# A change to a kernel

A Trainium2 kernel in raw Bass. Each change is traced through the code before it is run; then its result is given, and at the end why.

## The inputs

From the reference program:

~~~python
D_MODEL = 2048
BATCH = 1
SEQ = 512
DEPTH = 1
MEM_LEN = 256
MIX_W = D_MODEL
LRU_W = MIX_W // 4
LRU_BLOCKS = 4
LRU_CONV = 4
LRU_C = 8.0
ML_W = 3 * MIX_W // 8
ML_HEADS = 4
ML_DH = ML_W // ML_HEADS
ML_QKV_BLOCK = 4
ML_CONV = 4
ML_CHUNK = 128
MO_W = MIX_W - LRU_W - ML_W
MO_HEADS = 6
MO_DH = MO_W // MO_HEADS
MOBA_BLOCK = 256
MOBA_TOPK = 3
MOBA_Q_CHUNK = 16
XA_HEADS = 4
XA_DH = 128
XA_W = XA_HEADS * XA_DH
RMS_EPS = 1e-6
LN_EPS = 1e-5
NEG_INF = -1e30
SPLIT_SIZES = (LRU_W, LRU_W, ML_W, ML_W, ML_W, ML_HEADS, ML_HEADS, MO_W, MO_W, MO_W, MO_W)
IN_COLS = sum(SPLIT_SIZES)
SPLIT_POINTS = tuple(int(v) for v in np.cumsum(SPLIT_SIZES)[:-1])
N_MEM = 256
EPS = 1e-6
NEG = -1e30
POOL_WINDOWS = (2, 4, 8, 16)
POOL_GROUPS = 4
POOL_GW = D_MODEL // 8
POOL_W = POOL_GROUPS * POOL_GW
SWA_CONFIGS = ((128, 1), (512, 4), (2048, 16))
SWA_GROUPS = 3
SWA_HPG = 4
SWA_HEADS = SWA_GROUPS * SWA_HPG
HEAD_DIM = 128
SWA_QKV = SWA_HEADS * HEAD_DIM
BLK = 128
GLA_HEADS = 4
def setup_inputs(seed=0):
    out = dict(first_inputs(seed))
    for name, value in second_inputs(seed + 1).items():
        if name != "x":
            out[name + "_2"] = value
    return out
def setup_inputs(seed=0):
    import zlib
    import numpy as np
    out = dict(_drawn_inputs(seed))
    spreads = {}
    factors = {'lru_ba': 8.0,
     'lru_bx': 8.0,
     'ml_conv_b': 3.846,
     'ml_bi': 8.0,
     'ml_norm_g': 5.972,
     'xa_norm_g': 8.0,
     'mem_norm_g': 8.0,
     'g_mem_2': 8.0,
     'pool_scale_2': 21.849,
     'w_alpha_2': 4.757,
     'b_alpha_2': 8.0,
     'g_gla_2': 8.0,
     'w_br_swa_2': 3.183}
    for name, (base, spread) in spreads.items():
        noise = np.random.default_rng([zlib.crc32(name.encode()), seed]).standard_normal(out[name].shape)
        drawn = base * np.exp(spread * noise) if base else spread * noise
        out[name] = jnp.asarray(drawn.astype(out[name].dtype))
    for name, factor in factors.items():
        out[name] = (out[name] * factor).astype(out[name].dtype)
    return out
~~~

## The kernel

This version passes the check below. Parts that the changes do not touch are left out, as marked.

~~~python
from contextlib import ExitStack
import concourse.bass as bass
from concourse import mybir
ALU = mybir.AluOpType
ACT = mybir.ActivationFunctionType
AX = mybir.AxisListType.X
F32 = mybir.dt.float32
F32R = mybir.dt.float32r
U32 = mybir.dt.uint32
P = 128
T = 512
NT = T // P
D = 2048
KT = D // P
M = 256
# ... lines 16 to 28 left out
MO_HEADS, XA_HEADS, SWA_GROUPS, SWA_HPG, MEM_HEADS = 6, 4, 3, 4, 4
# ... lines 30 to 36 left out
M_REGION = 44480
# ... lines 38 to 47 left out
PARAM = {}
# ... lines 49 to 59 left out
NPARAM = _c
CAUSAL = [(0, t + 1) for t in range(NT)]
WINDOW = [(max(t - 1, 0), min(t + 1, 2)) for t in range(NT)]
FULL = [(0, 2)] * NT
SWA_COLS = (0, 896, 1408, 1920)
# ... lines 65 to 71 stand in the diff
        assert len(set(self.names)) == len(self.names)
    def value(self, name, task=0):
        return task * len(self.names) + self.names.index(name) + 1
class Chain:
    def __init__(self, eng, sem):
        self.eng, self.sem, self.base, self.n = eng, sem, 0, 0
# ... lines 78 to 81 left out
    def inc(self, ins):
        ins.then_inc(self.sem, 1)
        self.n += 1
    def enter(self, i, per):
        self.before = self.base + self.n
# ... lines 87 to 90 left out
def build(nc, a, out, stop=None):
    with ExitStack() as ctx:
        base = (nc.sbuf_base + 63) // 64 * 64
        place = [base]
        def take(size):
            at = place[0]
            place[0] += (size + 63) // 64 * 64
            return at
        def at(name, shape, offset, dt=F32):
            return nc.alloc_sbuf_tensor_at(name, shape, dt, offset=offset)
# ... lines 101 to 105 left out
        class Region:
            def __init__(self, *stretches):
                self.stretches = [list(s) for s in stretches]
            def __call__(self, name, shape, dt=F32):
                n = 4
                for d in shape[1:]:
                    n *= d
                n = (n + 63) // 64 * 64
                for s in self.stretches:
                    if s[0] + n <= s[1]:
                        s[0] += n
                        return at(name, shape, s[0] - n, dt)
                raise ValueError(f"no room for {name}: {n} in {self.stretches}")
# ... lines 119 to 123 left out
        m_at = take(M_REGION)
        m_end = m_at + M_REGION
# ... lines 126 to 129 left out
        k1, v1 = at("k1", [P, 4, M], kv1_at), at("v1", [P, 4, 2, P], kv1_at + 4096)
# ... lines 131 to 148 left out
        S = [psum(f"s{i}") for i in range(4)]
        TB = [psum("t0"), psum("t1")]
        def sem(name):
            return ctx.enter_context(nc.semaphore(name))
# ... lines 153 to 157 left out
        ht_ready, yh_ready = sem("ht_ready"), sem("yh_ready")
# ... lines 159 to 169 left out
        def wait(eng, ev, name, task=0):
# ... lines 171 to 186 left out
        l_xc, l_tr, l_ti, l_t, l_rd, l_q, l_a, l_s, l_h, l_tz, l_sz = [
            lru(f"l_{n}", [P, T]) for n in "xc tr ti t rd q a s h tz sz".split()]
        ml = Region((m_at, m_at + 27648), (m_at + 32768, m_end))
        mb = Region((m_at + 27648, m_at + 32768))
# ... lines 191 to 193 left out
        m_e = [at("m_e0", [P, 1280], xy_at + 10 * 2048), ml("m_e1", [P, 1280])]
# ... lines 195 to 198 left out
        m_wd, m_bdmask = at("m_wd", [P, 3, 6, 4], xy_at + 7 * 2048), at("m_bdmask", [P, P], xy_at + 8 * 2048)
        mr = Region((xy_at + 10 * 2048, xy_at + 16 * 2048))
        r_ig, r_f, r_b, r_r = [mr(f"r_{n}", [P, T]) for n in "ig f b r".split()]
        m_g, m_gc = mr("m_g", [P, T]), mr("m_gc", [P, NT, P])
        m_vc = m_uc
        mo = Region((m_at, m_end))
        a_v, a_q, a_k, a_vt, a_z = [mo(f"a_{n}", [P, T]) for n in "v q k vt z".split()]
        a_l, a_pt = mo("a_l", [P, 1280]), mo("a_pt", [P, 1280])
        a_st = mo("a_st", [P, 12])
        a_strip = mo("a_strip", [P, T])
# ... lines 209 to 217 stand in the diff
        gf_row = at("gf_row", [P, D], m_at)
        lr_at = m_at + 7 * 2048
        lr_raw, lr_w = at("lr_raw", [P, KT, 16], lr_at), at("lr_w", [P, KT * 32 + 96], lr_at + 1024, F32R)
        x3u = at("x3u", [P, NT, T], lr_at + 4096 + 64)
        n_diag = at("n_diag", [P, NT, P], o_at)
        g_vt = at("g_vt", [P, NT, GLA_HEADS * GLA_DV], xy_at)
        gl = Region((kv1_at, kv1_at + 8192), (m_at + 32768, m_end), (xy_at + 16384, xy_at + 32768))
        g_kkt, g_at, g_mask = [gl(f"g_{n}", [P, NT, P]) for n in "kkt at mask".split()]
# ... lines 226 to 229 left out
        g_o = at("g_o", [P, NT, GLA_DV], gl.stretches[2][0])
        g_kt, g_kk, g_x, g_b, g_e, g_y, g_qt = [gl(f"g_{n}", [P, T]) for n in "kt kk x b e y qt".split()]
# ... lines 232 to 234 left out
        mg = Region((m_at + 32768, m_end))
        e_th, e_tmp = [mg("e_th0", [P, T]), mg("e_th1", [P, T])], mg("e_tmp", [P, T])
        yh = at("yh", [P, 8, T], m_at, F32R)
        yl = at("yl", [P, 8, T], m_at + 16384, F32R)
        y_f = at("y_f", [P, 8, T], m_at + 16384)
        sw = Region((m_at + 8192, m_at + 16384), (m_at + 24576, m_end), (kv1_at, kv1_at + 8192))
# ... lines 241 to 257 left out
        mm = Region((m_at + 32768, m_end), (kv1_at, kv1_at + 8192))
        c_q, c_z0, c_z1 = [mm(f"c_{n}", [P, T]) for n in "q z0 z1".split()]
        c_z = [c_z0, c_z1]
        c_st = mm("c_st", [P, 12])
        c_l = at("c_l", [P, 1024], kv1_at)
        c_pt = at("c_pt", [P, 1024], kv1_at + 4096)
        x3t = at("x3t", [P, NT, D], m_at)
        g_row = at("g_row", [P, D], m_at + 32768)
        y_tok = at("y_tok", [P, NT, D], xy_at)
# ... lines 267 to 269 left out
        x_r = small[:, 38:42]
        HT_X, HT_Y, HT_X1, HT_U, HT_H2, HT_MERGED = range(0, 6 * KT, KT)
        Z_X1 = 1
        YH_XA, YH_GLA, YH_SWA, YH_MEM, YH_POOL, YH_END = 0, 4, 12, 16, 20, 28
        A_MO, A_XA, A_MEM = 0, 6, 10
        def ready(n):
            return not isinstance(n, int) or n > 0
        def classes(t):
            return t.rearrange("p (i c b) -> p b c i", c=4, b=4)
        def need(eng, s, n):
            if ready(n):
# ... lines 281 to 288 stand in the diff
        par_pe, par_dve = sem("par_pe"), sem("par_dve")
        mem_t = [sem("mem_t0"), sem("mem_t1")]
        mem_hi, mem_ready = sem("mem_hi"), [sem("mem_ready0"), sem("mem_ready1")]
        in_ss, in_root, in_rec, in_diag, r_rows, r_mem_kept = [sem(f"in_{n}") for n in "ss root rec diag rows mem_kept".split()]
# ... lines 293 to 296 left out
        mlg_in, mlg_hi, mlg_ready, mlg_done = [sem(f"mlg_{n}") for n in "in hi ready done".split()]
        mlg_pe, mlg_act, mlg_dve = events("mlg_pe", "gates g"), events("mlg_act", "ln rows gc"), \
            events("mlg_dve", "rows")
        ml_pe = events("ml_pe", "qk0 v0 qk1 v1 qk2 la0 lb0 v2 o0 la1 o1 sa0 sb0 sc0 lb1 num0 o2 sa1 sb1 sc1 num1 "
                       "y0 y1 y2")
        ml_act = events("ml_act", "th0 q0 th1 vt0 q1 th2 vt1 q2 o0 f0 d0 vt2 o1 f1 d1 o2 z0 z1 root z2")
        ml_dve = events("ml_dve", "uc0 k0 v0 uc1 k1 v1 uc2 k2 v2 ot0 ot1 ea0 eb0 ec0 h0 ot2 ea1 eb1 ec1 h1 hn y")
        gla_pe = events("gla_pe", "kk at kv o ot")
        gla_wh, gla_zp, gla_ln, gla_bc, gla_ex = [sem(f"gla_{n}") for n in "wh zp ln bc ex".split()]
        gla_act = events("gla_act", "z0 z1 sq root hi0 hi1")
        gla_kkt_done, gla_qt = sem("gla_kkt_done"), sem("gla_qt")
        gla_dve = events("gla_dve", "kt kk at st o")
        gla_yd = events("gla_yd", "y0 y1")
        lr_in, lr_hi, lr_ready, glr_done, glr_kept = [sem(n) for n in "lr_in lr_hi lr_ready glr_done glr_kept".split()]
        gv_done, gv_act, gv_dve = sem("gv_done"), sem("gv_act"), sem("gv_dve")
        gf_in, x2_t, x2_sq, x2_sq3 = [sem(n) for n in "gf_in x2_t x2_sq x2_sq3".split()]
        x3_kept, x3_out, x2_ms, x2_root = [sem(n) for n in "x3_kept x3_out x2_ms x2_root".split()]
        h2_diag, r_pe, r_kept = [sem(n) for n in "h2_diag r_pe r_kept".split()]
# ... lines 315 to 323 left out
        yh_f, yh_hi = [sem(n) for n in "yh_f yh_hi".split()]
# ... lines 325 to 360 left out
            def unit(b, j, w, c):
                half(b, j, w[0:1024, bass.ds(c, P)])
                half(b, j + 1, w[1024:2048, bass.ds(c, P)])
# ... lines 364 to 536 left out
        def _(pe):
# ... lines 538 to 553 left out
            def unit(b, j, qb, q, cols=(0, T), fresh=None, among=None, behind={}):
                bank_wait(qb, q)
                dst = proj[q % 2][:, 0:cols[1] - cols[0]]
                f = None if fresh is None else (ht_ready, fresh)
                then = dict(behind) if among is None else {**behind, 8: among}
                ends = sorted({*then, 8, 16})
                for k0, k1 in zip([0] + ends, ends):
                    accumulate(b, j + k0 // 8, dst, range(k0, k1), k0 % 8, ht_hi, ht_lo, cols, k0 == 0, k1 == 16, f,
                               part=k1 % 8 > 0)
                    if k1 in then:
                        then[k1]()
            def taken(qb, q):
                pe.wait_ge(bank_free[q % 2], qb + q // 2 + 1)
            def transposes(dst, srcs):
                for n, src in enumerate(srcs):
                    k, m = src.shape
                    ins = pe.transpose(dst[0:m, n * P:n * P + k], src, ident[0:k, 0:k])
                return ins
            def blocks(tile, n=NT):
                return [tile[:, t * P:(t + 1) * P] for t in range(n)]
# ... lines 574 to 675 left out
            for pr in range(ML_PAIRS):
# ... lines 677 to 680 left out
                order = [0]
# ... lines 682 to 769 left out
                if pr == 0:
                    wait(pe, mlg_act, "rows")
                    transposes(TB[1], blocks(m_g)).then_inc(mlg_pe.sem, 1)
# ... lines 773 to 787 left out
            def scores(n, q, k, geo, k0=None, all_taken=None):
                pe.wait_ge(att_ok, n + 1)
                for t, (b0, nb) in enumerate(geo):
# ... lines 791 to 794 left out
                    pe.matmul(S[t][:, 0:nb * P], q[:, t * P:(t + 1) * P], k[:, b0 * P:(b0 + nb) * P],
                              start=True, stop=True).then_inc(att_s, 1)
            def probs_t(n, l, geo, ts):
                offs = [sum(g[1] for g in geo[:t]) * P for t in range(NT)]
                for t in ts:
                    pe.wait_ge(att_w, n * 4 + t + 1)
                    transposes(TB[t % 2], [l[:, offs[t] + x * P:offs[t] + (x + 1) * P] for x in range(geo[t][1])]
                               ).then_inc(att_p, 1)
            def values(n, l, pt, v, geo, begun=False):
                offs = [sum(g[1] for g in geo[:t]) * P for t in range(NT)]
                def product(t):
                    b0, nb = geo[t]
                    pe.wait_ge(att_c, n * 4 + t + 1)
                    for x in range(nb):
                        ins = pe.matmul(S[0][:, t * P:(t + 1) * P], v(b0 + x), pt[:, offs[t] + x * P:offs[t] + (x + 1) * P],
                                        start=x == 0, stop=x == nb - 1)
                    return ins
                if not begun:
                    probs_t(n, l, geo, range(2))
                for t in range(2):
                    product(t)
                    probs_t(n, l, geo, (t + 2,))
# ... lines 817 to 825 stand in the diff
            def tok(t):
                return lambda b: t[:, b * P:(b + 1) * P]
            def moba_head(b, qb, i, last=False):
                unit(b, 0, qb, 0)
                unit(b, 2, qb, 1)
                taken(qb, 0)
                v_t((att_y, i + 1), a_v)
# ... lines 833 to 836 left out
                def moba_probs():
                    pe.wait_ge(att_vc, i + 1)
                    probs_t(i, a_l, CAUSAL, range(2))
                unit(b, 6, qb, 3, behind={1: moba_scores} if last else {1: moba_scores, 14: moba_probs})
                if not last:
                    moba_values(i, True)
            def moba_values(i, begun=False):
                pe.wait_ge(att_vc, i + 1)
# ... lines 845 to 864 left out
            def token_sums(count, acc, dst):
                pe.wait_ge(norm_acc, count)
                for t in range(NT):
                    ins = pe.matmul(dst[:, 4 * t:4 * t + 4], acc[:, t * P:(t + 1) * P], ones[:, 0:4], start=True, stop=True)
# ... lines 869 to 898 stand in the diff
                        bank_wait(Q2["xwo"], q)
                    accumulate(wb, 0, proj[q][:], [kt], q + 2 * kt, o_hi, o_lo, (0, T), kt == 0, kt == 3,
                               (yh_ready, YH_XA), part=kt < 3, done=q == 1)
            unit(b, 0, qb, 0, fresh=HT_X1)
            token_sums(Z_X1 + KT, n_acc, TB[1])
# ... lines 904 to 927 stand in the diff
                pe.wait_ge(bank_free[1], Q2["xwo"] + 2 * g + 2)
                for t in range(NT):
                    if g:
                        pe.wait_ge(x3_kept, 4 * g - 3 + t)
                    transposes(S[t], [xy[:, 4 * g + n, t * P:(t + 1) * P] for n in range(4)]).then_inc(x2_t, 1)
            for n in range(2, KT):
                bank_wait(Q2["xwo"], n)
                accumulate(H4["xwo"], n // 2, proj[n % 2][:], range(4), n % 2, o_hi, o_lo, (0, T), True, True,
# ... lines 936 to 938 left out
            def v_rows(blk, t, kts):
                for kt in kts:
                    pe.wait_ge(lo_done, th(H4["gv"], kt))
                    pe.wait_ge(ht_ready, HT_U + kt + 1)
                    wh, wl = [w[:, kt % RING, blk * T:blk * T + T] for w in (w_hi, w_lo)]
                    for m, (x, w) in enumerate(((ht_hi, wh), (ht_lo, wh), (ht_hi, wl))):
                        ins = pe.matmul(VB[blk][t][:], x[:, kt, t * P:(t + 1) * P], w, start=kt == 0 and m == 0,
                                        stop=kt == KT - 1 and m == 2)
                    if blk == 1 and t == NT - 1:
# ... lines 948 to 985 left out
            def gla_o(i):
                wait(pe, gla_dve, "st", i)
# ... lines 988 to 1005 left out
            def gla_scores(i):
                wait(pe, gla_dve, "kk", i)
                transposes(TB[0], blocks(g_kk)).then_inc(gla_pe.sem, 1)
# ... lines 1009 to 1020 left out
            def low_rank():
                pe.wait_ge(lr_ready, 1)
                pe.wait_ge(gv_act, 2)
                narrow(TB[1][:], lr_w, 32, HT_H2).then_inc(glr_done, 1)
# ... lines 1025 to 1049 left out
            def merge(name, yh0, behind=None):
# ... lines 1051 to 1054 left out
                def four(i, begun=True, last=False):
                    b, qb = i * 3 + b0, i * 4 + q0
                    for t in range(4):
                        if t < 3 or not last:
                            unit(b, 2 + 3 * t, qb, 2 * t + 2)
                        if not t and not begun:
                            pe.wait_ge(yh_ready, yh0 + 8)
# ... lines 1062 to 1070 left out
            def swa_scores(qb, i, g):
# ... lines 1072 to 1074 left out
                else:
                    pe.wait_ge(yh_f, i + XA_HEADS)
# ... lines 1077 to 1097 left out
            def swa_probs(i, x):
# ... lines 1099 to 1102 left out
                transposes(TB[x % 2], [w_l[:, c:c + P] for c in range(c0, c1, P)]).then_inc(swa_pe.sem, 1)
            def swa_values(i, x):
                g = max(x - 1, 0)
                pe.wait_ge(att_vc, i * 3 + MO_HEADS + g + 1)
# ... lines 1107 to 1154 left out
            def merge_sm_four(i, first):
                b, qb = i * 5 + H4["merge_sm"], i * 8 + Q2["merge_sm"]
                for t in range(4):
# ... lines 1158 to 1161 left out
                    if first and t == 0:
                        pe.wait_ge(yh_ready, YH_MEM + 3)
                    for x in range(2):
                        bank_wait(qb, 4 * t + 2 + x)
                        if first and t == 0 and x:
                            pe.wait_ge(yh_ready, YH_MEM + 4)
# ... lines 1168 to 1215 left out
        def _(act):
# ... lines 1217 to 1232 left out
            def phase_end():
                phase[0] += 1
                act.wait_ge(act_chain, link.base + link.n)
                act.sem_inc(act_phase, 1)
# ... lines 1237 to 1246 left out
            def in_square(n):
# ... lines 1248 to 1256 left out
                act.activation(unread[:], src, ACT.Square, accum_out=r_in[:, n:n + 1]).then_inc(in_ss, 1)
# ... lines 1258 to 1263 left out
            for kt in range(KT):
# ... lines 1265 to 1272 left out
                if kt == 11:
                    act.wait_ge(in_ss, 8)
                    act.activation(r_in, r_in, ACT.Sqrt, scale=1.0 / D, bias=eps_rms).then_inc(in_root, 1)
# ... lines 1276 to 1308 left out
            act.activation(lru_half_c, lru_half_c, ACT.Ln, bias=ones[:, 0:1]).then_inc(lru_lam, 1)
# ... lines 1310 to 1327 left out
            def lru_gate(i):
                wait(act, lru_pe, "gates", i)
                link(act.activation(l_tr[:], S[0][:], ACT.Tanh, scale=0.5, bias=lru_hba[:, bass.ds(i, 1)]))
                act.activation(l_ti[:], S[1][:], ACT.Tanh, scale=0.5, bias=lru_hbx[:, bass.ds(i, 1)]).then_inc(lru_act.sem, 1)
                c = lru_half_c[:, bass.ds(i, 1)]
                act.activation(l_t[:], l_tr[:], ACT.Tanh, scale=c, bias=c).then_inc(lru_act.sem, 1)
# ... lines 1334 to 1353 left out
            for pr in range(ML_PAIRS):
                order = [0]
# ... lines 1356 to 1393 left out
                def ml_oz(x):
# ... lines 1395 to 1400 left out
                    act.sem_inc(free, 1)
# ... lines 1402 to 1404 left out
                def ml_far(hh):
                    wait(act, mlg_act, "gc")
                    wait(act, ml_pe, f"la{hh}", pr)
                    for kt in range(NT - 1):
                        ins = act.activation(m_ew(hh, kt, kt + 1, NT - 1 - kt), S[3][:, (kt + 1) * P:T], ACT.Exp,
                                             bias=m_gc[:, kt, 2 * pr + hh:2 * pr + hh + 1])
# ... lines 1411 to 1413 left out
                def ml_near(hh):
                    wait(act, ml_pe, f"lb{hh}", pr)
                    for kt in range(NT):
                        ins = act.activation(m_ew(hh, kt, kt), S[3][:, kt * P:(kt + 1) * P], ACT.Exp,
                                             bias=m_gc[:, kt, 2 * pr + hh:2 * pr + hh + 1])
# ... lines 1419 to 1423 left out
                if pr == 0:
# ... lines 1425 to 1429 left out
                    act.activation(r_b[0:4, :], r_b[0:4, :], ACT.Ln, bias=ones[0:4, 0:1]).then_inc(mlg_act.sem, 1)
# ... lines 1431 to 1439 left out
                if pr == 0:
                    wait(act, mlg_dve, "rows")
                    act.activation(m_g[64:68, :], r_ig[0:4, :], ACT.Exp).then_inc(mlg_act.sem, 1)
                ml_th(2)
                ml_ahead(4)
                if pr == 0:
                    wait(act, mlg_pe, "g")
                    act.activation(m_gc[:], TB[1][:].rearrange("p (c n) -> p c n", n=P), ACT.Copy).then_inc(mlg_act.sem, 1)
# ... lines 1448 to 1470 left out
            def exps(n, st, l, geo, masked):
                offs = [sum(g[1] for g in geo[:t]) * P for t in range(NT)]
                for t, (b0, nb) in enumerate(geo):
                    act.wait_ge(att_l, n * 4 + t + 1)
                    lt = l[:, offs[t]:offs[t] + nb * P]
                    act.activation(lt, lt if masked else S[t][:, 0:nb * P], ACT.Exp, bias=st[:, t:t + 1],
                                   accum_out=st[:, 4 + t:5 + t]).then_inc(att_e, 1)
            def weighted(n, st, l, geo):
                offs = [sum(g[1] for g in geo[:t]) * P for t in range(NT)]
                act.wait_ge(att_rc, n + 1)
                for t in range(NT):
                    lt = l[:, offs[t]:offs[t] + geo[t][1] * P]
                    act.activation(lt, lt, ACT.Copy, scale=st[:, 8 + t:9 + t]).then_inc(att_w, 1)
            def copies(n, pt, geo, ts=range(NT)):
                offs = [sum(g[1] for g in geo[:t]) * P for t in range(NT)]
                for t in ts:
                    nb = geo[t][1]
                    act.wait_ge(att_p, n * 4 + t + 1)
                    act.activation(pt[:, offs[t]:offs[t] + nb * P], TB[t % 2][:, 0:nb * P], ACT.Copy).then_inc(att_c, 1)
# ... lines 1490 to 1492 left out
            def moba_head(b, i, begun, last=False):
# ... lines 1494 to 1500 left out
                act.wait_ge(att_vt, i + 1)
                act.wait_ge(att_ok, i + 1)
                act.activation(a_vt[:], TB[0][:], ACT.Copy).then_inc(att_vc, 1)
# ... lines 1504 to 1515 left out
                act.wait_ge(att_y, i + 1)
# ... lines 1517 to 1524 left out
            act.wait_ge(att_y, MO_HEADS)
# ... lines 1526 to 1528 left out
            act.wait_ge(att_y, MO_HEADS + 1)
# ... lines 1530 to 1556 left out
            squares(xy[:, KT - 1, :], n_sq[:], Z_X1 + KT - 1)
            x1_highs(range(12, KT))
            ahead(H4["xq"], 1, 1)
            nt = {"rstd": n_rstd, "t": [n_t0, n_t1]}
            def xa_query(h):
# ... lines 1562 to 1580 stand in the diff
            act.activation(x_r, TB[1][:, 0:16].rearrange("p (t c) -> p t c", c=4)[:, :, 0], ACT.Sqrt, scale=1.0 / D,
                           bias=eps_rms).then_inc(norm_root, 1)
            act.dma_start(gf_row[:], a["final_norm_g"].rearrange("(o d) -> o d", o=1).to_broadcast([P, D])).then_inc(gf_in, 16)
# ... lines 1584 to 1602 stand in the diff
                act.wait_ge(x2_t, 4 * g + t + 1)
                need(act, x2_sq, 4 * g + t)
                act.activation(n_t0[:], S[t][:], ACT.Square, accum_out=n_ss[:, 4 * t + g:4 * t + g + 1]).then_inc(x2_sq, 1)
            def x3_square(g, t):
                act.wait_ge(x3_kept, 4 * g + t + 1)
                need(act, x2_sq3, 4 * g + t)
                k = 16 + 4 * t + g
                act.activation(n_t1[:], x3u[:, t, :], ACT.Square, accum_out=n_ss[:, k:k + 1]).then_inc(x2_sq3, 1)
# ... lines 1611 to 1613 left out
            for n in range(KT + 1):
                if n % 2 == 0 and n < KT:
                    ahead(H4["xwo"], n // 2, 1)
                elif n == KT - 1:
                    ahead(H4["gv"], 0, 1)
                elif n == KT:
# ... lines 1620 to 1648 left out
            def v_kept(blk):
                for t in range(2):
                    act.wait_ge(gv_done, 4 * blk + t + 1)
# ... lines 1652 to 1661 left out
            def merge(name, branch, parts=("first", "rest")):
                b0, q0 = H4[name], Q2[name]
                def gate(b, j, q, n, t):
                    unit_in(b, j + 1)
                    need(act, bank_free[1], q)
                    act.activation(e_th[t % 2][:], proj[0][:], ACT.Tanh, scale=0.5,
                                   bias=par[:, bass.ds(n + PARAM["b_merge"] + branch * KT, 1)]
# ... lines 1669 to 1689 left out
            def gla_root(i):
# ... lines 1691 to 1698 left out
                act.activation(g_rs, g_sq, ACT.Sqrt, scale=1.0 / GLA_DV, bias=eps_rms).then_inc(gla_act.sem, 1)
            def gla_kkt(i):
                wait(act, gla_pe, "kk", i)
                act.activation(g_kkt[:], TB[0][:].rearrange("p (c n) -> p c n", n=P), ACT.Copy).then_inc(gla_kkt_done, 1)
            def gla_logs(i):
# ... lines 1704 to 1709 left out
                act.activation(g_e[:], g_e[:], ACT.Ln, bias=ones[:, 0:1]).then_inc(gla_ln, 1)
# ... lines 1711 to 1753 left out
            def swa_high(i):
                act.wait_ge(yh_f, i + XA_HEADS + 1)
                act.activation(yh[:, bass.ds(i, 1), :], w_z[:].rearrange("p (a n) -> p a n", a=1), ACT.Copy
                               ).then_inc(yh_hi, 1)
# ... lines 1758 to 1785 left out
            def swa_copy(i, x):
                wait(act, swa_pe, f"p{x}", i)
                c0, c1 = SWA_SETS[x]
                act.activation(w_pt[:, x % 2, 0:c1 - c0], TB[x % 2][:, 0:c1 - c0], ACT.Copy).then_inc(swa_act.sem, 1)
# ... lines 1790 to 1793 left out
            def swa_head(b, i, before):
                for g in range(SWA_GROUPS + 1):
# ... lines 1796 to 1812 left out
                    act.wait_ge(att_vt, i * 3 + MO_HEADS + g + 1)
                    act.activation(w_vt[:, g, :], TB[0][:], ACT.Copy).then_inc(att_vc, 1)
# ... lines 1815 to 1817 left out
                act.activation(w_wt, w_wt, ACT.Exp).then_inc(swa_act.sem, 1)
                unit_in(b, 19)
                act.wait_ge(yh_ready, i + YH_SWA)
# ... lines 1821 to 1830 left out
            def mem_high(i):
                act.wait_ge(yh_f, i + 9)
                act.activation(yh[:, i + 4, :], c_z[i % 2][:], ACT.Copy).then_inc(yh_hi, 1)
            for i in range(MEM_HEADS):
# ... lines 1835 to 1841 left out
                act.wait_ge(att_s, (i + A_MEM) * 4)
# ... lines 1843 to 1847 left out
                if i > 1:
                    act.wait_ge(yh_ready, i - 1 + YH_MEM)
# ... lines 1850 to 1852 left out
            def merge_sm_gate(b, qb, i, t, x):
                unit_in(b, 5 * t + 1 + 2 * x)
                need(act, bank_free[x], qb + 2 * t)
                act.activation(e_th[x][:], proj[x][:], ACT.Tanh, scale=0.5,
                               bias=par[:, bass.ds(i * 4 + PARAM["b_merge"] + (1, 3)[x] * KT + t, 1)]
# ... lines 1858 to 1867 left out
            act.wait_ge(yh_ready, YH_MEM + n)
# ... lines 1869 to 1883 left out
            for g in range(POOL_GROUPS):
                for u in range(4):
# ... lines 1886 to 1891 left out
                    else:
                        x = u - 2
                        if g or x:
                            act.wait_ge(yh_ready, YH_POOL + 2 * g + x)
# ... lines 1896 to 1943 left out
        def _(dve):
            link = Chain(dve, dve_chain)
            MUL, ADD, SUB, MAX, MIN = ALU.mult, ALU.add, ALU.subtract, ALU.max, ALU.min
# ... lines 1947 to 2105 left out
            for pr in range(ML_PAIRS):
                order = [0]
# ... lines 2108 to 2217 left out
                dve.sem_inc(ml_var, 1)
# ... lines 2219 to 2241 left out
            def logits(n, st, l, geo, strip=None, slope=None, s0=0):
                offs = [sum(g[1] for g in geo[:t]) * P for t in range(NT)]
                for t, (b0, nb) in enumerate(geo):
                    dve.wait_ge(att_s, n * 4 + t + 1)
# ... lines 2246 to 2251 left out
                    dve.tensor_reduce(st[:, t:t + 1], src, AX, MAX, negate=True).then_inc(att_l, 1)
            def keys(k, bank, free):
                for t in range(NT):
                    tt = slice(t * P, (t + 1) * P)
                    dve.tensor_copy(k[:, tt], bank[:, tt]).then_inc(att_k if t < NT - 1 else free, 1)
            def inverted(n, st):
                dve.wait_ge(att_e, n * 4 + NT)
                dve.reciprocal(st[:, 8:12], st[:, 4:8]).then_inc(att_rc, 1)
            link(dve.tensor_scalar(a_strip[:], dist[:], 0.0, MASKED, ALU.is_gt, MUL))
            link(dve.tensor_tensor(a_strip[:], a_strip[:], dist[:], ADD))
            dve.sem_inc(att_ok, 1)
            dve.sem_inc(att_y, 1)
# ... lines 2264 to 2268 left out
            def moba_gate(i):
                wait(dve, moz_act, "z", i)
                link(dve.scalar_tensor_tensor(a_z[:], a_z[:], 1.0, proj[1][:], ADD, MUL))
                dve.sem_inc(bank_free[1], 1)
            def moba_y(i):
                dve.wait_ge(att_o, i + 1)
                dve.scalar_tensor_tensor(xy[:, i + 10, :], a_z[:], 0.5, S[0][:], MUL, MUL).then_inc(att_y, 1)
                dve.wait_ge(att_y, i + 2)
                dve.sem_inc(att_ok, 1)
# ... lines 2278 to 2326 left out
            x1_lows(range(12, KT))
            dve.wait_ge(norm_root, 1)
            link(dve.reciprocal(x_r, x_r))
            def rounded(y, hi, lo, y_from):
# ... lines 2331 to 2364 stand in the diff
            def x3_rows(g, t):
                dve.wait_ge(x2_sq, 4 * g + t + 1)
                if g and t == 0:
                    dve.wait_ge(x3_out, 16 * g)
# ... lines 2369 to 2410 left out
            def v_kept(blk):
                for t in range(2, NT):
                    if blk == 1 and t == NT - 1:
                        unit_in(H4["gv"], KT - 1)
                    else:
                        dve.wait_ge(gv_done, 4 * blk + t + 1)
                    dve.tensor_scalar(g_vt[:, t, blk * T:blk * T + T], VB[blk][t][:], r_h2[:, t:t + 1], None, MUL
                                      ).then_inc(gv_dve if blk else bank_free[t - 2], 1)
# ... lines 2419 to 2432 left out
            dve.tensor_copy(g_lr[:], TB[1][0:32, :]).then_inc(glr_kept, 1)
            def gla_gate(i, x):
                wait(dve, gla_act, f"z{x}", i)
                link(dve.scalar_tensor_tensor(g_z[:, x, :], g_z[:, x, :], 1.0, proj[x][:], ADD, MUL))
                dve.sem_inc(bank_free[x], 1)
# ... lines 2438 to 2458 left out
            def gla_tiles(i):
# ... lines 2460 to 2463 left out
                for x in range(2):
                    wait(dve, gla_act, f"hi{x}", i)
                    y = y_f[:, 2 * i + x, :]
                    dve.tensor_tensor(yl[:, 2 * i + x, :], y, yh[:, 2 * i + x, :].bitcast(F32), SUB).then_inc(yh_ready, 1)
            def gla_decay(i):
                dve.wait_ge(gla_ln, i + 1)
                link(dve.scalar_tensor_tensor(g_x[:], g_x[:], 0.0, g_e[:], MIN, SUB))
                for h in range(2):
                    tt = slice(h * 256, h * 256 + 256)
# ... lines 2473 to 2478 left out
            for i in range(GLA_HEADS):
# ... lines 2480 to 2499 left out
                dve.sem_inc(bank_free[1], 1)
                dve.sem_inc(gla_dve.sem, 1)
# ... lines 2502 to 2505 left out
                wait(dve, gla_pe, "at", i)
# ... lines 2507 to 2564 left out
            def swa_keys(g):
                bank, free = proj[g % 2], bank_free[g % 2]
                for t in range(NT):
                    tt = slice(t * P, (t + 1) * P)
# ... lines 2569 to 2573 left out
            def swa_logits(i, g):
                slope = swa_slopes[:, bass.ds(i + 4 * g, 1)]
                if g:
# ... lines 2577 to 2580 left out
                    dve.tensor_reduce(w_far[:, 8 * g - 8:8 * g - 4], lt, AX, MAX, negate=True).then_inc(swa_dve.sem, 1)
                    return
                for t, (b0, nb) in enumerate(WINDOW):
# ... lines 2584 to 2587 left out
                    dve.tensor_reduce(w_near[:, t:t + 1], lt, AX, MAX, negate=True).then_inc(swa_dve.sem, 1)
# ... lines 2589 to 2617 left out
            def swa_classes(i):
# ... lines 2619 to 2622 left out
                dve.tensor_reduce(w_ac, sel, AX, ADD).then_inc(swa_dve.sem, 1)
            def swa_y(i):
# ... lines 2625 to 2627 left out
                dve.wait_ge(yh_f, i + XA_HEADS + 1)
                rounded(w_z[:], yh[:, i, :], yl[:, i, :], i + XA_HEADS + 1)
            def swa_head(b, i, before):
# ... lines 2631 to 2639 left out
                dve.sem_inc(bank_free[1], 1)
# ... lines 2641 to 2646 left out
            dve.wait_ge(yh_ready, YH_SWA + 4)
            phase_end()
            def mem_y(i):
                dve.wait_ge(att_o, i + A_MEM + 1)
                dve.scalar_tensor_tensor(c_z[i % 2][:], c_z[i % 2][:], 0.5, S[0][:], MUL, MUL).then_inc(yh_f, 1)
                dve.wait_ge(yh_f, i + 9)
                dve.sem_inc(att_ok, 1)
            def mem_low(i):
                dve.wait_ge(yh_f, i + 9)
                rounded(c_z[i % 2][:], yh[:, i + 4, :], yl[:, i + 4, :], i + 9)
            for i in range(MEM_HEADS):
                if i:
                    mem_y(i - 1)
                wait(dve, mem_act, "z", i)
# ... lines 2661 to 2669 stand in the diff
            dve.wait_ge(yh_ready, YH_MEM + 4)
            phase_end()
            with dve.Fori(0, 4) as i:
                link.enter(i, 8)
                b, qb = i * 5 + H4["merge_sm"], i * 8 + Q2["merge_sm"]
# ... lines 2675 to 2687 left out
            for tile in (*p_u, *p_s):
                link.inc(dve.memset(tile[:, 0:16], 0.0))
# ... lines 2690 to 2693 left out
            for g in range(POOL_GROUPS):
# ... lines 2695 to 2711 left out
                for x in range(2):
                    wait(dve, pool_act, f"z{x}", g)
                    link(dve.scalar_tensor_tensor(p_z[:], p_z[:], 1.0, proj[x][:], ADD, MUL))
                    dve.sem_inc(bank_free[x], 1)
# ... lines 2716 to 2720 left out
                    dve.scalar_tensor_tensor(yl[:, 2 * g + x, :], p_z[:], 0.5, yh[:, 2 * g + x, :].bitcast(F32), MUL, SUB
                                             ).then_inc(yh_ready, 1)
            dve.wait_ge(yh_ready, YH_END)
# ... lines 2724 to 2733 left out
            dve.sem_inc(merged_done, 1)
            lows(xy, HT_MERGED, 0.5, range(6))
            merged(15, b, qb, 3, False, 11)
            dve.sem_inc(merged_done, 1)
# ... lines 2738 to 2753 left out
            for t in range(NT):
                dve.wait_ge(y2_act, 13 + t)
                dve.tensor_reduce(y_v[:, t:t + 1], y_ss[:, 4 * t:4 * t + 4], AX, ADD).then_inc(fin_ss, 1)
                dve.tensor_tensor(y_tok[:, t, 3 * T:], BANKS[1][t][:], g_row[:, 3 * T:], MUL).then_inc(y2_dve, 1)
                dve.wait_ge(fin_root, t + 1)
                dve.reciprocal(y_r[:, t:t + 1], y_v[:, t:t + 1]).then_inc(fin_rstd, 1)
# ... lines 2760 to 2787 left out
~~~

## The check

Each version is built for the chip and then run in the instruction-level simulator with its race detector on. The run must end, and the outputs must be finite and agree with the reference within bounds. A version can fail by a data race, a semaphore race, a deadlock, NaN or inf, wrong values, a read of memory that it has not written, or a refusal by the build. The simulator fills memory that was never written with NaN and refuses most reads of bytes that still belong to an earlier tile. The race detector takes semaphore waits and drains, with what follows from them, as order. Queue order serves between TensorE's matmuls and transposes, except in the row-tile case below; on another engine it does not order a compute instruction's write after an earlier compute instruction's read, whatever the distance. It also counts as data races, when nothing orders them, two engines on one PSUM bank and 32-partition quadrant, reads included; two matmuls from different row tiles of one tiling mode into one bank and quadrant; and two Pool instructions in which different Q7 cores both read or both write the same 16 partitions, the cores being counted from each operand's start partition. A wait on an engine's compute instruction covers its earlier compute instructions. Most reads of SBUF or PSUM bytes last written under another tensor's name are refused, padding included.

## Change 1, to the kernel above

~~~diff
--- before.py
+++ after.py
@@ -65,7 +65,8 @@
 SWA_SETS = ((0, 384), (384, 896), (896, 1408), (1408, 1920))
 X_LOADS = (2, 4, 5, 6)
 IN_SQUARES = {1: 0, 2: 1, 5: 4, 6: 2, 7: 3, 8: 5, 9: 6, 10: 7}
-XA_ORDER = [[(h + x) % NT for x in range(NT)] for h in range(XA_HEADS)]
+XA_SCORES = ((0, 1), (2, 3), (0, 1), (3, 0))
+XA_OUT = (0, 2, 1, 2)
 class Events:
     def __init__(self, sem, names):
         self.sem, self.names = sem, names.split()
@@ -209,9 +210,10 @@
         nrm = Region((m_at, m_end))
         n_acc, n_sq, n_x0, n_x1, n_rstd, n_t0, n_t1 = [
             nrm(f"n_{n}", [P, T]) for n in "acc sq x0 x1 rstd t0 t1".split()]
-        b_q, b_o = nrm("b_q", [P, T]), nrm("b_o", [P, T])
-        b_st = nrm("b_st", [P, 12])
-        b_l, b_pt = nrm("b_l", [P, 1024]), nrm("b_pt", [P, 1024])
+        b_q = nrm("b_q", [P, T])
+        b_st = [nrm(f"b_st{i}", [P, 12]) for i in range(2)]
+        b_l = [nrm("b_l0", [P, 1024]), at("b_l1", [P, 1024], m_at + 8192)]
+        b_pt = nrm("b_pt", [P, 1024])
         o_at = nrm.stretches[0][0]
         o_hi, o_lo = nrm("o_hi", [P, 4, T], F32R), nrm("o_lo", [P, 4, T], F32R)
         n_ss = nrm("n_ss", [P, 48])
@@ -281,8 +283,8 @@
                 eng.wait_ge(s, n)
         att_s, att_l, att_e, att_p, att_c = [sem(f"att_{n}") for n in
                                              "scores logits exps probs_t probs_copied".split()]
-        att_o, att_ok, att_ot, att_y, att_vt, att_vc = [sem(f"att_{n}") for n in
-                                                        "out out_kept out_t y v_t v_copied".split()]
+        att_o, att_ok, att_y, att_vt, att_vc = [sem(f"att_{n}") for n in
+                                                        "out out_kept y v_t v_copied".split()]
         att_k, att_rc, att_w = [sem(f"att_{n}") for n in "k sums_inverted weighted".split()]
         norm_sum, norm_root, norm_t, norm_hi = [sem(f"norm_{n}") for n in "sum root t hi".split()]
         norm_sq, norm_acc = sem("norm_sq"), sem("norm_acc")
@@ -817,9 +819,6 @@
                 for t in range(2, NT):
                     ins = product(t)
                 ins.then_inc(att_o, 1)
-            def out_t(n, o):
-                pe.wait_ge(att_ok, n + 2)
-                transposes(TB[0], blocks(o)).then_inc(att_ot, 1)
             def v_t(y, v):
                 pe.wait_ge(*y)
                 transposes(TB[0], blocks(v)).then_inc(att_vt, 1)
@@ -869,30 +868,41 @@
                 ins.then_inc(norm_sum, 1)
             b, qb, wb = H4["xq"], Q2["xq"], H4["xwo"]
             def xa_scores(h):
-                n = A_XA + h
                 taken(qb, h)
-                for t in XA_ORDER[h]:
-                    if t == XA_ORDER[h][-1]:
-                        pe.wait_ge(att_ok, n + 1)
-                    pe.matmul(S[t][:, 0:M], b_q[:, t * P:(t + 1) * P], k1[:, h, :], start=True, stop=True).then_inc(att_s, 1)
-            def xa_values(h):
-                n, order = A_XA + h, XA_ORDER[h]
-                def product(x):
-                    t = order[x]
-                    pe.wait_ge(att_c, n * 4 + x + 1)
+                for x in range(2):
+                    if h == 0:
+                        pe.wait_ge(att_ok, A_XA + 1)
+                    elif h == 2:
+                        pe.wait_ge(yh_ready, YH_XA + 1)
+                    elif h == 3:
+                        pe.wait_ge(att_e, (A_XA + 2) * 4 + 2)
+                    for t in (2 * x, 2 * x + 1):
+                        ins = pe.matmul(S[XA_SCORES[h][x]][:, t % 2 * M:t % 2 * M + M], b_q[:, t * P:(t + 1) * P], k1[:, h, :],
+                                        start=True, stop=True)
+                    ins.then_inc(att_s, 2)
+            def xa_probs(h, ts):
+                n = (A_XA + h) * 4
+                for t in ts:
+                    pe.wait_ge(att_w, n + t + 1)
+                    if t >= 2:
+                        pe.wait_ge(att_c, n + t - 1)
+                    transposes(TB[t % 2], [b_l[h % 2][:, (2 * t + blk) * P:(2 * t + blk + 1) * P] for blk in range(2)]
+                               ).then_inc(att_p, 1)
+            def xa_products(h, ts):
+                if h == 3 and 0 in ts:
+                    pe.wait_ge(yh_ready, YH_XA + 2)
+                for t in ts:
+                    pe.wait_ge(att_c, (A_XA + h) * 4 + t + 1)
                     for blk in range(2):
-                        ins = pe.matmul(S[h][:, t * P:(t + 1) * P], b_pt[:, (2 * t + blk) * P:(2 * t + blk + 1) * P],
-                                        v1[:, h, blk, :], start=blk == 0, stop=blk == 1)
-                    return ins
-                for x, t in enumerate(order):
-                    pe.wait_ge(att_e, n * 4 + x + 1)
-                    if x >= 2:
-                        pe.wait_ge(att_c, n * 4 + x - 1)
-                    transposes(TB[x % 2], [b_l[:, (2 * t + blk) * P:(2 * t + blk + 1) * P] for blk in range(2)]
-                               ).then_inc(att_p, 1)
-                    if x:
-                        product(x - 1)
-                product(NT - 1).then_inc(att_o, 1)
+                        ins = pe.matmul(S[XA_OUT[h]][:, t * P:(t + 1) * P], v1[:, h, blk, :],
+                                        b_pt[:, (2 * t + blk) * P:(2 * t + blk + 1) * P], start=blk == 0, stop=blk == 1)
+                if NT - 1 in ts:
+                    ins.then_inc(att_o, 1)
+            def xa_turn(h):
+                xa_products(h, (0,))
+                xa_probs(h, (2,))
+                xa_products(h, (1,))
+                xa_probs(h, (3,))
             def xwo_part(kt):
                 for q in range(2):
                     if kt == 0:
@@ -904,24 +914,25 @@
             unit(b, 2, qb, 1)
             pe.wait_ge(att_y, MO_HEADS + 1)
             xa_scores(0)
-            unit(b, 4, qb, 2)
-            xa_values(0)
-            xa_scores(1)
-            unit(b, 6, qb, 3, among=lambda: out_t(A_XA, b_o))
+            unit(b, 4, qb, 2, behind={4: lambda: xa_scores(1), 13: lambda: xa_probs(0, range(2))})
+            xa_turn(0)
+            xa_products(0, (2, 3))
+            unit(b, 6, qb, 3, behind={6: lambda: xa_scores(2), 13: lambda: xa_probs(1, range(2))})
             pe.wait_ge(yh_ready, YH_XA + 1)
-            xa_values(1)
-            xa_scores(2)
-            out_t(A_XA + 1, b_o)
+            xa_turn(1)
+            xa_scores(3)
+            xa_products(1, (2, 3))
+            xa_probs(2, range(2))
             xwo_part(0)
+            xa_turn(2)
             pe.wait_ge(yh_ready, YH_XA + 2)
-            xa_values(2)
-            xa_scores(3)
-            out_t(A_XA + 2, b_o)
             xwo_part(1)
+            xa_products(2, (2, 3))
+            xa_probs(3, range(2))
+            xa_turn(3)
+            xa_products(3, (2, 3))
             pe.wait_ge(yh_ready, YH_XA + 3)
-            xa_values(3)
             xwo_part(2)
-            out_t(A_XA + 3, b_o)
             xwo_part(3)
             def x2_rows(g):
                 pe.wait_ge(bank_free[0], Q2["xwo"] + 2 * g + 2)
@@ -1562,19 +1573,22 @@
                 unit_in(H4["xq"], 2 * h + 1)
                 act.wait_ge(att_s, 4 * (A_XA + h))
                 act.activation(b_q[:], proj[h % 2][:], ACT.Copy, scale=HEAD_SCALE).then_inc(bank_free[h % 2], 1)
-            def xa_exps(h):
-                for x, t in enumerate(XA_ORDER[h]):
-                    act.wait_ge(att_l, (A_XA + h) * 4 + x + 1)
-                    act.activation(b_l[:, t * M:(t + 1) * M], S[t][:, 0:M], ACT.Exp, bias=b_st[:, t:t + 1],
-                                   scale=x_r[:, t:t + 1], accum_out=b_st[:, 4 + t:5 + t]).then_inc(att_e, 1)
-            def xa_copies(h):
-                for x, t in enumerate(XA_ORDER[h]):
-                    act.wait_ge(att_p, (A_XA + h) * 4 + x + 1)
-                    act.activation(b_pt[:, t * M:(t + 1) * M], TB[x % 2][:, 0:M], ACT.Copy).then_inc(att_c, 1)
+            def xa_exps(h, ts=range(NT)):
+                st = b_st[h % 2]
+                for t in ts:
+                    act.wait_ge(att_l, (A_XA + h) * 4 + 2 * (t // 2) + 2)
+                    act.activation(b_l[h % 2][:, t * M:(t + 1) * M], S[XA_SCORES[h][t // 2]][:, t % 2 * M:t % 2 * M + M],
+                                   ACT.Exp, bias=st[:, t:t + 1], scale=x_r[:, t:t + 1], accum_out=st[:, 4 + t:5 + t]
+                                   ).then_inc(att_e, 1)
+            def xa_copies(h, ts):
+                for t in ts:
+                    act.wait_ge(att_p, (A_XA + h) * 4 + t + 1)
+                    act.activation(b_pt[:, t * M:(t + 1) * M], TB[t % 2][:, 0:M], ACT.Copy).then_inc(att_c, 1)
             def xa_high(h):
-                act.wait_ge(att_ot, h + 1)
-                act.activation(o_hi[:, h, :], TB[0][:], ACT.Copy).then_inc(yh_hi, 1)
-            act.sem_inc(att_w, NT * XA_HEADS)
+                act.wait_ge(att_o, A_XA + h + 1)
+                act.activation(o_hi[:, h, :], S[XA_OUT[h]][:], ACT.Copy).then_inc(yh_hi, 1)
+            def xa_weighted(h):
+                weighted(A_XA + h, b_st[h % 2], b_l[h % 2], FULL)
             xa_query(0)
             ahead(H4["xq"], 2)
             act.wait_ge(norm_sum, 1)
@@ -1584,19 +1598,28 @@
             xa_query(1)
             ahead(H4["xq"], 4)
             xa_exps(0)
-            xa_copies(0)
+            xa_weighted(0)
+            xa_exps(1)
+            xa_weighted(1)
+            xa_copies(0, (0, 1))
             xa_query(2)
+            xa_copies(0, (2, 3))
+            xa_high(0)
             ahead(H4["xq"], 6)
-            xa_exps(1)
-            xa_high(0)
-            xa_copies(1)
+            xa_exps(2)
+            xa_weighted(2)
+            xa_copies(1, (0, 1))
             xa_query(3)
-            xa_exps(2)
+            xa_copies(1, (2, 3))
+            xa_exps(3, (0, 1))
             xa_high(1)
-            xa_copies(2)
-            xa_exps(3)
+            xa_copies(2, (0, 1))
+            xa_exps(3, (2, 3))
+            xa_copies(2, (2, 3))
+            xa_weighted(3)
+            xa_copies(3, (0, 1))
             xa_high(2)
-            xa_copies(3)
+            xa_copies(3, (2, 3))
             xa_high(3)
             act.dma_start(lr_raw[:], w2[:, C_GLR:C_GLR + 16].rearrange("(k p) n -> p k n", p=P)).then_inc(lr_in, 16)
             def x2_square(g, t):
@@ -2331,34 +2354,30 @@
                 dve.wait_ge(yh_hi, y_from)
                 dve.tensor_tensor(lo, y, hi.bitcast(F32), SUB).then_inc(yh_ready, 1)
             def xa_logits(h):
-                for x, t in enumerate(XA_ORDER[h]):
-                    dve.wait_ge(att_s, (A_XA + h) * 4 + x + 1)
-                    link(dve.tensor_reduce(b_st[:, t:t + 1], S[t][:, 0:M], AX, MAX, negate=True))
-                    dve.tensor_tensor(b_st[:, t:t + 1], b_st[:, t:t + 1], x_r[:, t:t + 1], MUL).then_inc(att_l, 1)
-            def xa_out(h):
-                dve.wait_ge(att_o, A_XA + h + 1)
-                link(dve.reciprocal(b_st[:, 8:12], b_st[:, 4:8]))
-                for t in range(NT):
-                    tt = slice(t * P, (t + 1) * P)
-                    ins = dve.tensor_scalar(b_o[:, tt], S[h][:, tt], b_st[:, 8 + t:9 + t], None, MUL)
-                    if t < NT - 1:
-                        link.inc(ins)
-                ins.then_inc(att_ok, 1)
+                st = b_st[h % 2]
+                for x in range(2):
+                    dve.wait_ge(att_s, (A_XA + h) * 4 + 2 * x + 2)
+                    two = S[XA_SCORES[h][x]][:].rearrange("p (t n) -> p t n", n=M)
+                    link(dve.tensor_reduce(st[:, 2 * x:2 * x + 2], two, AX, MAX, negate=True))
+                    dve.tensor_tensor(st[:, 2 * x:2 * x + 2], st[:, 2 * x:2 * x + 2], x_r[:, 2 * x:2 * x + 2], MUL
+                                      ).then_inc(att_l, 2)
+            def xa_inverted(h):
+                inverted(A_XA + h, b_st[h % 2])
             def xa_low(h):
-                rounded(TB[0][:], o_hi[:, h, :], o_lo[:, h, :], h + 1)
-            dve.sem_inc(att_rc, XA_HEADS)
+                rounded(S[XA_OUT[h]][:], o_hi[:, h, :], o_lo[:, h, :], h + 1)
             xa_logits(0)
-            xa_out(0)
+            xa_inverted(0)
             xa_logits(1)
+            xa_inverted(1)
             xa_low(0)
-            xa_out(1)
             xa_logits(2)
+            xa_inverted(2)
+            xa_logits(3)
             xa_low(1)
-            xa_out(2)
-            xa_logits(3)
+            xa_inverted(3)
             xa_low(2)
-            xa_out(3)
             xa_low(3)
+            dve.sem_inc(att_ok, XA_HEADS)
             dve.sem_inc(yh_f, XA_HEADS)
             link.inc(dve.memset(lr_w[:, KT * 32:].bitcast(F32), 0.0))
             dve.wait_ge(gf_in, 16)
@@ -2661,9 +2680,9 @@
                 link(dve.scalar_tensor_tensor(c_z[i % 2][:], c_z[i % 2][:], 1.0, proj[1][:], ADD, MUL))
                 dve.sem_inc(bank_free[1], 1)
                 logits(i + A_MEM, c_st, c_l, FULL)
-                inverted(i + A_MEM, c_st)
                 if i:
                     mem_low(i - 1)
+                inverted(i + A_MEM, c_st)
             n = MEM_HEADS - 1
             mem_y(n)
             mem_low(n)
~~~

### Trace

1. Hunks in order.
- XA_ORDER becomes XA_SCORES and XA_OUT, which choose the S banks.
- b_o is dropped; b_st and b_l are doubled, with b_l1 at m_at+8192. Everything `nrm` allocates afterwards moves, o_at included.
- att_ot is removed.
- PE: `out_t` is removed; new scores, probs, products and a new schedule.
- ACT: `weighted` per head, `xa_high` reads S, new order.
- DVE: paired maxima, `inverted`, `xa_low` reads S; att_ok gets one increment of 4.
- Memory heads: `inverted` moves after `mem_low`.

2. Banks. The heads' scores sit in (S0,S1), (S2,S3), (S0,S1), (S3,S0), and their outputs in S0, S2, S1, S2. Can head 0's products hit unread scores? They wait on att_c, whose ACT copies follow `xa_exps(0)`, and DVE's maxima precede the exps. Head 2's scores in S0 wait yh_ready 1, after `xa_high(0)` and `xa_low(0)`. Head 3's first pair goes to S3, last read by `xa_exps(1)`. Its second goes to S0, and att_e >= 34 says exps t=0,1 of head 2 have read it. Head 3's output in S2 waits yh_ready 2, after `xa_low(1)`. `xa_exps` of a pair waits for both maxima of that bank (att_l +2 or +4), so ACT and DVE do not share it.

3. TB banks and b_pt. t=2 waits att_c n+1, the copy of t=0. `xa_probs(1, range(2))` comes after `xa_products(0, (2, 3))`, which waited for head 0's copies 3 and 4. A copy into b_pt for head 1 waits att_p, raised by PE after head 0's products. Token sums in TB1 are read by ACT's Sqrt before any att_w of this phase. These accesses are ordered.

4. b_l and b_st. `xa_exps(2)` rewrites b_l0 after `xa_copies(0, (2, 3))`, hence after its last transposes; `xa_exps(3)` likewise follows `xa_copies(1, (2, 3))`. Statistics: `xa_logits(2)` writes columns 0..3 after att_e of head 0 in `inverted`; the exps of head 2 write 4..7 after att_rc of head 0; the reciprocal of head 2 follows its att_e, past `weighted(0)`. `weighted` is ACT reading its own output, and att_rc comes after att_e, so completion is waited for.

5. Counts. Moba leaves att_ok at 1+6=7 = A_XA+1, which head 0 waits for. The final +4 gives 11 = A_MEM+1. att_rc and att_w get 4 and 16 from the real instructions instead of the `sem_inc`s. att_s and att_l gain 4 per head. att_o gains one per head.

6. Could the schedule lock? PE issues head 1's scores at k=4 of unit 4; taken(qb,1) comes from `xa_query(1)`. ACT then runs exps(0), weighted(0), exps(1), weighted(1) with DVE's 0 and 1, and PE's probs(0) follow. `xa_high(0)` needs only head 0's products, before unit 6. Scores 2 need query 2 and `xa_low(0)`, both reachable. Query 3 follows copies (0,1) of head 1, whose probs are at k=13 of unit 6; unit 6's proj[1] is then taken. Heads 2 and 3 run the same way: DVE `inverted(3)` follows `xa_low(1)`, while ACT's high(1) precedes the last exps. No cycle appears.

7. Operand sense: product is v1 [keys, dh] stationary and b_pt [keys, tokens] moving, giving [dh, tokens], the layout o_hi wants without a transpose. The 1/sum factor is now applied per token row in b_l before transposing. Values agree.

8. Addresses relative to m_at. Seven 2048-byte tiles end at 14336. b_q ends at 16384, b_st0 at 16448, b_st1 at 16512, b_l0 at 20608, b_pt at 24704. So o_at = 24704, and o_hi is 24704..32896. b_l1 is 8192..12288, over n_rstd and n_t0. n_t0's next printed write is `x2_square`, after ACT waited att_p for head 3, so that one is ordered. Other uses of n_rstd are left out.

9. Which fixed offsets relied on the old layout? Formerly b_o ended at 18432, b_st at 18496, b_l at 22592, b_pt at 26688 = o_at. `x3u = at("x3u", [P, NT, T], lr_at + 4096 + 64)` starts at 14336+4160 = 18496 and takes 8192 bytes, to 26688. It ended exactly at the old o_at. Its line is unchanged, while o_hi now starts at 24704. x3u[:, 3, :] is 24640..26688, and o_hi[:, 0, :] is 24704..26752: 1984 bytes are shared.

10. Is o_hi still live when x3u is written? The xwo products read it up to the end: `for n in range(2, KT): ... accumulate(..., range(4), n % 2, o_hi, o_lo, ...)`. x2_rows(0) needs only outputs 0..3 kept, and x2_rows(1) waits `x3_kept` >= 4*1-3+t, at t=3 >= 4. x2_rows(1) needs outputs only to 7, so products for late n still follow it. DVE's x3_rows(0, 3) waits x2_sq >= 4; its writing line is left out, but `x3_square` reads `x3u[:, t, :]` upon x3_kept, and `x3_rows` waits x3_out before reuse, so x3u row 3 is filled there in group 0.

11. Is there an order between that write and PE's reads? x2_sq covers PE's x2_rows(0) transposes, but not its products for late n. PE goes on with further products, held by `bank_wait` on two alternating banks, so it can be issued ahead of DVE. Nothing printed makes DVE wait for those later products before writing row 3. A DVE write meets PE reads of o_hi[:, 0] unordered. Even where the write is ordered first, the later product for n beyond x2_rows(1) reads bytes last written under x3u's name, a refusal. The exact place of x2_rows in the loop is left out, so which symptom comes first is not wholly fixed.

12. Remaining places. n_diag, at o_at, also overlaps x3u now, later on. lr_raw (14336..15360) lies over b_q, and its DMA follows att_o of head 3. DVE's memset of lr_w's tail (17408..17792) now lies over b_l0, last read for head 2 and ordered through yh_hi. The moved mem `inverted` waits behind yh_hi of the previous head; ACT's order there is left out, so a hang there cannot be judged, and it lies later anyway.

13. Weighing: the new attention phase is consistent, but shrinking the allocations before o_at by 1984 bytes puts o_hi under x3u's last row while xwo still reads it. The first symptom is expected to be a data race between DVE's x3u write and PE's o_hi reads, with a refused read as the second possibility.

Verdict before the run: it fails with a data race (chance of passing: 4 in 100).

### Result

The version failed with a data race.

~~~text
RaceCondition: Single-core race (core 0)
WRITE(x3u_142) without proper synchronization with prior op READ(o_hi_136) which is PE instruction #4646, but this WRITE is only synchronized with PE instructions through #4631.
Prior Instruction I-5535 :  PE Matmult out=[dt.float32@proj1_set:[[512, 128], [1, 512]]] in=[dt.float32r@o_hi_136_set:[[2048, 128], [1, 512]], dt.float32r@w_lo_50_set+3200:[[4096, 128], [1, 128]]] start_tensor_calc=False stop_tensor_calc=False tile_size=(128, 128) tile_position=(0, 0) 
Current Instruction I-18489 : DVE TensorTensor wait:S[x2_sq]>=4 out=[dt.float32@x3u_142_set+1536:[[2048, 128], [1, 512]]] in=[dt.float32@s3_set:[[512, 128], [1, 512]], dt.float32@gf_row_139_set:[[2048, 128], [1, 512]]] op=AluOpType.mult  update:S[x3_kept]++1
~~~

## Why change 1 failed

Another version passed the same check. Against the failing version:

~~~diff
--- before.py
+++ after.py
@@ -214,9 +214,10 @@
         b_st = [nrm(f"b_st{i}", [P, 12]) for i in range(2)]
         b_l = [nrm("b_l0", [P, 1024]), at("b_l1", [P, 1024], m_at + 8192)]
         b_pt = nrm("b_pt", [P, 1024])
-        o_at = nrm.stretches[0][0]
-        o_hi, o_lo = nrm("o_hi", [P, 4, T], F32R), nrm("o_lo", [P, 4, T], F32R)
-        n_ss = nrm("n_ss", [P, 48])
+        o_at = m_at + 13 * 2048 + 64
+        behind_x3 = Region((o_at, m_end))
+        o_hi, o_lo = behind_x3("o_hi", [P, 4, T], F32R), behind_x3("o_lo", [P, 4, T], F32R)
+        n_ss = behind_x3("n_ss", [P, 48])
         gf_row = at("gf_row", [P, D], m_at)
         lr_at = m_at + 7 * 2048
         lr_raw, lr_w = at("lr_raw", [P, KT, 16], lr_at), at("lr_w", [P, KT * 32 + 96], lr_at + 1024, F32R)
~~~

The cause is address arithmetic. Relative to `m_at`, dropping `b_o` and adding a second 64-byte `b_st` makes `b_pt` end at 24704 instead of 26688, and `o_at = nrm.stretches[0][0]` follows it. `x3u` stays at `lr_at + 4096 + 64`, so `x3u[:, 3, :]` is 24640..26688 and `o_hi[:, 0, :]` is 24704..26752: 1984 shared bytes.

In the message, DVE writes `x3u_142_set+1536`, which is row 3 (3*512 elements), after only `x2_sq>=4`. That wait orders it behind PE through #4631. PE #4646 is a later xwo product into `proj1` that reads `o_hi` row 0, so nothing orders the pair. The message reports this missing order.

In the old kernel `b_o` put `o_at` exactly at 26688, the end of `x3u`.

The repair's `o_at = m_at + 13 * 2048 + 64` is 26688 again. Its region `behind_x3` holds `o_hi`, `o_lo` and `n_ss` up to 43264, below 44480. The bytes are disjoint, so the fault is cured and not merely silenced.

A chip would be harmed too. The engines run independently, by the Trainium skill's architecture overview. The xwo products for later n still need `o_hi`, so row 0 is overwritten while live.

The trace in hindsight. The forecast was right, by the true cause. Steps 9 to 11 decided it: 18496 + 8192 = 26688 against 24704, `x2_sq` >= 4, and PE running on past the x2_rows(0) transposes. All agree with the message. Step 10 inferred the DVE write of row 3 from a left-out line, and the message confirms it. Step 11's refused read under another tensor's name was not run. Step 12's `n_diag` overlap, through the same `o_at`, is absent from the passing version. The doubt there about the moved mem `inverted` is settled for the simulator: the passing version keeps it and ends. The bank, count and lock checks of steps 2 to 6 stand with that pass as well.

To carry over. When a change removes or resizes tensors in a bump-allocated region, recompute the region's cursor and compare it with every tensor placed at a fixed offset over the same bytes, such as `x3u`. Then check whether tensors allocated from the moved cursor are still read when the fixed one is written.
